# A change to a kernel

A Trainium2 kernel in Tile for eight cores. Each change is traced through the code before it is run; then its result is given, and at the end why.

## The inputs

From the reference program:

~~~python
D_MODEL = 2048
BATCH = 1
SEQ = 256
DEPTH = 2
POOL_WINDOWS = (2, 4, 8, 16)
N_POOL_GROUPS = len(POOL_WINDOWS)
POOL_GROUP_DIM = D_MODEL // N_POOL_GROUPS
HEAD_DIM = 128
N_HEADS = D_MODEL // HEAD_DIM
DILATED_BRANCHES = ((128, 1), (512, 4), (2048, 16))
ATTN_BLOCK = 128
D_FF = 128 * ((8 * D_MODEL // 3 + 127) // 128)
CONV_WIDTH = 3
N_A_LAYERS = DEPTH // 2
N_B_LAYERS = DEPTH - N_A_LAYERS
DEEPNORM_ALPHA = (2.0 * DEPTH) ** 0.25
DEEPNORM_BETA = (8.0 * DEPTH) ** -0.25
LN_EPS = 1e-5
NEG_INF = -1e30
kernel_name = "yoco_pool_dilated_attn_convffn_deepnorm"
_drawn_inputs = setup_float32
def setup_float32(seed: int = 0) -> dict:
    key = jax.random.key(0)
    ks = jax.random.split(key, 20)
    f32 = jnp.float32
    D, G, C, F = D_MODEL, N_POOL_GROUPS, POOL_GROUP_DIM, D_FF
    def nrm(k, shape, scale):
        return jax.random.normal(k, shape, f32) * scale
    return {
        "x": nrm(ks[0], (BATCH, SEQ, D), 1.0),
        "pool_w_in": nrm(ks[1], (N_A_LAYERS, D, D), D ** -0.5),
        "pool_w_grp": nrm(ks[2], (N_A_LAYERS, G, C, C), C ** -0.5),
        "pool_scale": 1.0 + nrm(ks[3], (N_A_LAYERS, D), 0.1),
        "pool_w_out": nrm(ks[4], (N_A_LAYERS, D, D), D ** -0.5 * DEEPNORM_BETA),
        "attn_w_q": nrm(ks[5], (N_B_LAYERS, D, D), D ** -0.5),
        "attn_w_o": nrm(ks[6], (N_B_LAYERS, D, D), D ** -0.5 * DEEPNORM_BETA),
        "shared_w_k": nrm(ks[7], (D, D), D ** -0.5),
        "shared_w_v": nrm(ks[8], (D, D), D ** -0.5 * DEEPNORM_BETA),
        "ffn_w_up": nrm(ks[9], (DEPTH, D, 2 * F), D ** -0.5 * DEEPNORM_BETA),
        "ffn_conv_w": nrm(ks[10], (DEPTH, CONV_WIDTH, 2 * F), CONV_WIDTH ** -0.5),
        "ffn_conv_b": nrm(ks[11], (DEPTH, 2 * F), 0.02),
        "ffn_w_down": nrm(ks[12], (DEPTH, F, D), F ** -0.5 * DEEPNORM_BETA),
        "ln1_g": 1.0 + nrm(ks[13], (DEPTH, D), 0.02),
        "ln1_b": nrm(ks[14], (DEPTH, D), 0.02),
        "ln2_g": 1.0 + nrm(ks[15], (DEPTH, D), 0.02),
        "ln2_b": nrm(ks[16], (DEPTH, D), 0.02),
    }
def setup_float32(seed=0):
    import zlib
    import numpy as np
    out = dict(_drawn_inputs(seed))
    spreads = {}
    factors = {'ffn_conv_b': 8.0}
    for name, (base, spread) in spreads.items():
        noise = np.random.default_rng([zlib.crc32(name.encode()), seed]).standard_normal(out[name].shape)
        drawn = base * np.exp(spread * noise) if base else spread * noise
        out[name] = __import__('jax').numpy.asarray(drawn.astype(out[name].dtype))
    for name, factor in factors.items():
        out[name] = (out[name] * factor).astype(out[name].dtype)
    return out
def setup_inputs():
    return {k: jnp.asarray(v).astype(jnp.bfloat16) for k, v in setup_float32(0).items()}
~~~

## The kernel

This version passes the check below.

~~~python
import numpy as np
import ml_dtypes
from concourse import bass, mybir
from concourse.replica_groups import get_cc_xor_peer_info
BF = mybir.dt.bfloat16
F32 = mybir.dt.float32
I32 = mybir.dt.int32
A = mybir.AluOpType
ACTF = mybir.ActivationFunctionType
ALPHA = float(4.0 ** 0.25)
EPS = 1e-5
FS = 688
NPAIR = 6
GROUPS = [list(range(8))]
def input_shard_spec():
    e8 = ("core_a", "core_b", "hbm")
    g4 = ("core_a", "core_b")
    return {
        "pool_w_in": (None, None, e8),
        "pool_w_grp": (None, g4, None, "hbm"),
        "pool_scale": (None, e8),
        "pool_w_out": (None, e8, None),
        "attn_w_q": (None, None, e8),
        "attn_w_o": (None, e8, None),
        "shared_w_k": (None, e8),
        "shared_w_v": (None, e8),
        "ffn_w_down": (None, e8, None),
    }
def _consts():
    bf = ml_dtypes.bfloat16
    i = np.arange(128)
    ident = np.eye(128)
    sel = (i[:, None] % 16 == np.arange(16)[None, :]).astype(np.float64)
    ones = np.full((128, 128), 1.0 / 2048)
    q, k = i[:, None], i[None, :]
    cd = (q >= k) * (1.0 + ((q - k) % 4 == 0) + ((q - k) % 16 == 0))
    dist = 128 + q - k
    cp = (dist <= 128) * 1.0 + (dist % 4 == 0) + (dist % 16 == 0)
    logc = lambda c: np.where(c > 0, np.log(np.maximum(c, 1.0)), -1e30)
    base = np.concatenate([ident, sel, ones], axis=1).astype(bf)
    masks = np.concatenate([logc(cp), logc(cd)], axis=1).astype(np.float32)
    pools = []
    for w in (2, 4, 8, 16):
        s, t = i[:, None], i[None, :]
        win = (s <= t) & (s > t - w)
        cntA = np.minimum(i + 1, w)
        m0 = win - cntA[None, :] * (s == t)
        m1 = win - w * (s == t)
        mp = ((s - 128) > t - w) * 1.0
        rc = np.stack([1.0 / cntA, np.full(128, 1.0 / w)], axis=1).astype(np.float32)
        mats = np.concatenate([m0, mp, m1], axis=1).astype(bf)
        pools.append(np.concatenate([mats, np.ascontiguousarray(rc).view(bf)], axis=1))
    return base, masks, np.stack(pools)
def kernel(tc, ins, outs):
    nc = tc.nc
    base_np, masks_np, pool_np = _consts()
    base_d = nc.inline_tensor(base_np, name="cbase")
    pool_d = nc.inline_tensor(pool_np, name="cpool")
    masks_d = nc.inline_tensor(masks_np, name="cmask")
    pid = nc.partition_id(engines=[mybir.EngineType.SP, mybir.EngineType.Activation])
    x = ins["x"]
    out = outs[0]
    import contextlib
    es = contextlib.ExitStack()
    with es:
        es.enter_context(tc.manual_schedule(engines={
            mybir.EngineType.PE, mybir.EngineType.Activation, mybir.EngineType.DVE,
            mybir.EngineType.Pool, mybir.EngineType.SP}))
        cst = es.enter_context(tc.sbuf_pool(name="cst", bufs=1))
        wts = es.enter_context(tc.sbuf_pool(name="wts", bufs=1))
        wk = es.enter_context(tc.sbuf_pool(name="wk", bufs=2))
        early_cm = tc.sbuf_pool(name="early", bufs=1)
        early = early_cm.__enter__()
        acc = es.enter_context(tc.psum_pool(name="acc", bufs=6))
        lnp = es.enter_context(tc.psum_pool(name="lnp", bufs=2))
        base = cst.tile([128, base_np.shape[1]], BF, name="base")
        ident = base[:, 0:128]
        sel = base[:, 128:144]
        ones = base[:, 144:272]
        masks = cst.tile([128, 256], F32, name="masks")
        poolm = cst.tile([128, 388], BF, name="poolm")
        rcb = poolm[:, 384:388].bitcast(F32)
        dnr = cst.tile([128, 2048], BF, name="dnr")
        actTs = [cst.tile([128, NPAIR, 128], BF, name=f"actT{h}") for h in range(2)]
        warm = cst.tile([128, 2], F32, name="warm")
        xt = [early.tile([128, 2048], BF, name=f"xt{h}") for h in range(2)]
        xown = [early.tile([16, 2048], BF, name=f"xown{h}") for h in range(2)]
        lnraw = cst.tile([128, 128], BF, name="lnraw")
        scraw = cst.tile([2, 128], BF, name="scraw")
        cvraw = cst.tile([16, FS], BF, name="cvraw")
        w_in = [early.tile([128, 8, 256], BF, name=f"w_in{i}") for i in range(2)]
        w_grp = [early.tile([128, 2, 256], BF, name=f"w_grp{i}") for i in range(2)]
        w_out = [early.tile([128, 2, 1024], BF, name=f"w_out{i}") for i in range(2)]
        hist, gates = [], []
        st = {}
        def dep(d, on):
            tc.add_manual_dep(d.ins, on.ins.name, mybir.DependencyInfo(mybir.DependencyClass.Sync, mybir.DependencyReason.DATA), reason="pace")
        def wdma(o, i):
            d = nc.sync.dma_start(out=o, in_=i)
            if len(hist) >= st.get("win", 3):
                dep(d, hist[-st.get("win", 3)])
            for g in gates:
                dep(d, g)
            gates.clear()
            hist.append(d)
        pending = []
        def pump(n=1000):
            for _ in range(min(n, len(pending))):
                pending.pop(0)()
        def MM(*a, **k):
            st["mm"] = nc.tensor.matmul(*a, **k)
        def pace(n=1):
            if pending:
                gate(st["mm"])
                pump(n)
        def gate(ins_):
            gates.append(ins_)
        grp = pid // 2
        nc.sync.dma_start(out=xt[0][:], in_=x[0, 0:128, :])
        nc.scalar.dma_start(out=poolm[:], in_=pool_d[bass.ds(grp, 1), :, :].rearrange("o p f -> (o p) f"))
        wi_r = ins["pool_w_in"][0].rearrange("(k p) c -> p k c", p=128)
        for i in range(2):
            nc.sync.dma_start(out=w_in[i][:], in_=wi_r[:, 8 * i:8 * i + 8, :])
        nc.scalar.dma_start(out=base[:], in_=base_d[:, :])
        nc.scalar.dma_start(out=scraw[:], in_=ins["pool_scale"][0].rearrange("(k p) -> k p", p=128))
        mine = (pid % 2) * 256
        for i, off in enumerate((mine, 256 - mine)):
            nc.sync.dma_start(out=w_grp[i][:], in_=ins["pool_w_grp"][0, 0, bass.ds(off, 256), :].rearrange("(k p) c -> p k c", p=128))
        wo_r = ins["pool_w_out"][0].rearrange("(k p) c -> p k c", p=128)
        nc.sync.dma_start(out=w_out[0][:], in_=wo_r[:, :, 0:1024])
        cwf = ins["ffn_conv_w"].rearrange("l j f -> (l j) f")
        cb = ins["ffn_conv_b"]
        def load_conv():
            for gv in range(2):
                off = pid * FS + 5504 * gv
                nc.sync.dma_start(out=cvraw[8 * gv:8 * gv + 6, :], in_=cwf[:, bass.ds(off, FS)])
                nc.sync.dma_start(out=cvraw[8 * gv + 6:8 * gv + 8, :], in_=cb[:, bass.ds(off, FS)])
        def load_rest(after):
            d = nc.sync.dma_start(out=w_out[1][:], in_=wo_r[:, :, 1024:2048])
            dep(d, after)
            nc.sync.dma_start(out=xt[1][:], in_=x[0, 128:256, :])
            for h in range(2):
                nc.sync.dma_start(out=xown[h][:], in_=x[0, bass.ds(pid * 16 + 128 * h, 16), :])
            for n, nm in enumerate(("ln1_g", "ln1_b", "ln2_g", "ln2_b")):
                nc.sync.dma_start(out=lnraw[32 * n:32 * n + 32, :], in_=ins[nm].rearrange("l (k p) -> (l k) p", p=128))
            load_conv()
        upw = {}
        dnw = {}
        wide = {}
        def queue_up(l, part):
            src = ins["ffn_w_up"][l].rearrange("(k p) f -> p k f", p=128)
            if part == 0:
                wide[l] = wts.tile([128, 16, 752], BF, name=f"upw{l}", tag="upw", bufs=2)
            w = wide[l]
            def load(gv, off, cn, nk, d0):
                kn = 16 // nk
                for kh in range(nk):
                    def go(kh=kh):
                        ks = slice(kn * kh, kn * kh + kn)
                        s = src[:, ks, bass.ds(pid * FS + 5504 * gv + off, cn)]
                        if d0 is not None:
                            wdma(w[:, ks, d0:d0 + cn], s)
                            return
                        t = wts.tile([128, kn, cn], BF, name=f"up{l}_{gv}_{kh}", tag=f"up_{gv}_{kh}")
                        wdma(t[:], s)
                        for k in range(kn):
                            upw[l, gv, kn * kh + k] = t[:, k, :]
                    pending.append(go)
            if part == 0:
                load(0, 0, 320, 2, 0)
                load(1, 0, 256, 4, None)
            else:
                load(1, 256, 432, 4, 320)
                load(0, 304, 384, 4, None)
        def up_lhs(l, i, gv, k):
            w = wide[l]
            if i == 5:
                return w[:, k, 256:368]
            j = i if i < 2 else i - 2
            if (i < 2) == (gv == 0):
                c = 128 * j if gv == 0 else 368 + 128 * j
                return w[:, k, c:c + 128]
            return upw[l, gv, k][:, 128 * j:128 * j + 128]
        def queue_dn(l):
            src = ins["ffn_w_down"][l]
            def main(c):
                t = wts.tile([128, 5, 512], BF, name=f"dn{l}_{c}", tag=f"dn{c}")
                cs = slice(c * 512, c * 512 + 512)
                wdma(t[:, 0:2, :], src[0:256, cs].rearrange("(k p) c -> p k c", p=128))
                wdma(t[:, 2:5, :], src[304:688, cs].rearrange("(k p) c -> p k c", p=128))
                dnw[l, c] = t
            def rem():
                wdma(dnr[0:48, :], src[256:304, :])
                dnw[l, 4] = dnr
            pending.extend([lambda: main(0), rem, lambda: main(1), lambda: main(2), lambda: main(3)])
        queue_up(0, 0)
        queue_up(0, 1)
        queue_dn(0)
        lnv = cst.tile([128, 128], F32, name="lnv")
        scv = cst.tile([128, 2], F32, name="scv")
        cvv = cst.tile([128, 5, 16], F32, name="cvv")
        cvr = cst.tile([112, 8], F32, name="cvr")
        def prep_params1():
            ps2 = lnp.tile([128, 2], BF, name="ps_prm2", tag="ln")
            nc.tensor.transpose(ps2[:], scraw[:], ident[0:2, 0:2])
            nc.vector.tensor_copy(scv[:], ps2[:])
        def prep_params2():
            ps = lnp.tile([128, 128], BF, name="ps_prm", tag="ln")
            nc.tensor.transpose(ps[:], lnraw[:], ident)
            nc.vector.tensor_copy(lnv[:], ps[:])
        def prep_params3():
            ps3 = lnp.tile([128, 7, 16], BF, name="ps_prm3", tag="ln")
            for i, (c0, n) in enumerate(((0, 128), (128, 128), (304, 128), (432, 128), (560, 128), (256, 64), (192, 112))):
                nc.tensor.transpose(ps3[0:n, i, :], cvraw[:, c0:c0 + n], ident[0:16, 0:16])
            nc.vector.tensor_copy(cvv[:], ps3[:, 0:5, :])
            nc.vector.tensor_copy(cvr[0:64, :], ps3[0:64, 5, 0:8])
            nc.vector.tensor_copy(cvr[64:112, :], ps3[64:112, 6, 8:16])
        def cw(l, gv, j, i):
            c = 3 * l + j
            return cvr[:, c:c + 1] if i == 5 else cvv[:, i, 8 * gv + c:8 * gv + c + 1]
        def cbias(l, gv, i):
            c = 6 + l
            if i == 5:
                return cvr[0:48, c:c + 1] if gv == 0 else cvr[64:112, c:c + 1]
            return cvv[:, i, 8 * gv + c:8 * gv + c + 1]
        resid = {}
        def prep_resid(h):
            ps = lnp.tile([128, 256], F32, name="ps_res", tag="ln")
            for k in range(16):
                MM(ps[:, 16 * k:16 * k + 16], xown[h][:, 128 * k:128 * k + 128], ident[0:16, 0:16], start=True, stop=True)
            r = wk.tile([128, 256], BF, name=f"res{h}", tag=f"res{h}", bufs=1)
            nc.scalar.copy(r[:], ps[:])
            resid[h] = r
        def evac(o, i, n):
            return nc.vector.tensor_copy(o, i) if n % 2 else nc.scalar.copy(o, i)
        side = []
        convs = []
        def flush():
            while convs:
                convs.pop(0)()
        mults, silus = [], []
        def silu():
            while silus:
                silus.pop(0)()
        def mult():
            while mults:
                mults.pop(0)()
        def drip(n=1):
            if st.get("hold"):
                return
            for _ in range(min(n, len(side))):
                side.pop(0)()
        def open_round(items):
            aps, n, rx = [], 0, {}
            for kind, h in items:
                if kind == "px":
                    ts = [wk.tile([128, 2, 128], BF, name=f"peer{h}", tag="peer")]
                elif kind == "ag":
                    ts = [wk.tile([128, 8, 256], BF, name=f"hT{h}", tag=f"hT{h}")]
                elif kind == "rs":
                    ts = [wk.tile([128, c], BF, name=f"recv{h}_{i}", tag=f"recv{h}_{i}", bufs=1) for i, (_, c) in enumerate(PIECE)]
                else:
                    ts = [wk.tile([128, 512], BF, name=f"og{h}_{i}", tag=f"og{h}_{i}", bufs=1) for i in range(4)]
                rx[kind, h] = (ts, n)
                n += len(ts)
                aps += [t[:] for t in ts]
            cm = tc.collective(replica_groups=GROUPS, shared_outs=aps, sems=n)
            cc = cm.__enter__()
            for key, (ts, i) in rx.items():
                st["rx", key] = (ts, cc.sems[i:i + len(ts)])
            st["cm"], st["cc"] = cm, cc
        def close_round():
            st["cm"].__exit__(None, None, None)
        rounds = [[(k, h) for h in range(2) for k in ("rs", e)] for e in ("ag", "ag", "out")]
        def next_round():
            close_round()
            if rounds:
                open_round(rounds.pop(0))
        PIECE = ((0, 1536), (1536, 512))
        def p_xg(h):
            xg = early.tile([128, 16, 128], BF, name=f"xg{h}")
            for k4 in range(4):
                ps = acc.tile([128, 4, 128], F32, name="ps_xg", tag="acc")
                for kk in range(4):
                    k = 4 * k4 + kk
                    sl = slice(128 * k, 128 * k + 128)
                    if h == 0:
                        MM(ps[:, kk, :], xt[0][:, sl], poolm[:, 0:128], start=True, stop=True)
                    else:
                        MM(ps[:, kk, :], xt[0][:, sl], poolm[:, 128:256], start=True, stop=False)
                        MM(ps[:, kk, :], xt[1][:, sl], poolm[:, 256:384], start=False, stop=True)
                evac(xg[:, 4 * k4:4 * k4 + 4, :], ps[:], k4)
            st["xg", h] = xg
        def p_1(h, half):
            xg = st["xg", h]
            if half == 0:
                st["p1", h] = [acc.tile([128, 128], F32, name="ps_p1", tag="acc") for _ in range(2)]
            pss = st["p1", h]
            for k in range(8 * half, 8 * half + 8):
                for c in range(2):
                    MM(pss[c][:], w_in[k // 8][:, k % 8, 128 * c:128 * c + 128], xg[:, k, :], start=(k == 0), stop=(k == 15))
            if half == 0:
                return
            if h == 0:
                load_rest(st["mm"])
            pT = wk.tile([128, 2, 128], BF, name=f"pT{h}", tag="pT")
            nc.scalar.copy(pT[:, 0, :], pss[0][:])
            evac(pT[:, 1, :], pss[1][:], 1 - h)
            cc = st["cc"]
            (peer,), (sem,) = st["rx", ("px", h)]
            for arm in tc.SwitchCoreId([mybir.EngineType.Pool]):
                to = get_cc_xor_peer_info(arm.logical, 1, node_id_4=arm.node_id_4)
                cc.remote_dma(peer[:], pT[:], remote_sem=sem, pid=to.peer_pid, routing_id=to.peer_routing_id, dma_engine_mask=to.peer_dma_mask)
                cc.wait_inc(sem, to.peer_dma_mask.bit_count(), acquire=[peer[:]])
            st["pT", h] = (pT, peer)
        def p_2(h):
            mT = wk.tile([128, 2, 128], BF, name=f"mT{h}", tag="mT")
            ps = [acc.tile([128, 128], F32, name="ps_p2", tag="acc") for _ in range(2)]
            for i in range(2):
                if h == 0 and i == 1:
                    for _ in range(3):
                        junk = acc.tile([128, 512], F32, name="ps_j", tag="acc")
                        MM(junk[:], ident, w_in[0][:, 0:2, :].rearrange("p a b -> p (a b)"), start=True, stop=True)
                for e in range(2):
                    for c in range(2):
                        MM(ps[e][:], w_grp[i][:, c, 128 * e:128 * e + 128], st["pT", h][i][:, c, :], start=(i + c == 0), stop=(i + c == 2))
            nc.scalar.mul(mT[:, 0, :], ps[0][:], scv[:, 0:1])
            if h == 0:
                nc.vector.tensor_scalar(mT[:, 1, :], ps[1][:], scv[:, 1:2], None, A.mult)
            else:
                nc.scalar.mul(mT[:, 1, :], ps[1][:], scv[:, 1:2])
            st["mT", h] = mT
        def new_part(h):
            st["part", h] = [wk.tile([128, c], BF, name=f"part{h}_{i}", tag=f"part{h}_{i}", bufs=1) for i, (_, c) in enumerate(PIECE)]
        def part_out(h, n, ps, sc=None):
            c0, cn, eng = {0: (0, 512, 0), 1: (512, 512, 0 if st.get("dve_busy") else 1), 2: (1024, 512, 0), 3: (1536, 256, 1), 4: (1792, 256, 0)}[n]
            o = st["part", h][n // 3][:, c0 - 1536 * (n // 3):c0 - 1536 * (n // 3) + cn]
            if sc is None:
                evac(o, ps, eng)
            elif eng:
                nc.vector.tensor_scalar(o, ps, sc, None, A.mult)
            else:
                nc.scalar.mul(o, ps, sc)
            if n == 4:
                rs_send(h)
        def cols(n):
            return ((n, 512 * n, 512),) if n < 3 else ((3, 1536, 256), (4, 1792, 256))
        def p_3(h, n):
            if n == 0:
                new_part(h)
            mT = st["mT", h]
            for m, c0, cn in cols(n):
                ps = acc.tile([128, cn], F32, name="ps_p3", tag="acc")
                for e in range(2):
                    MM(ps[:], mT[:, e, :], w_out[n // 2][:, e, c0 - 1024 * (n // 2):c0 - 1024 * (n // 2) + cn], start=(e == 0), stop=(e == 1))
                part_out(h, m, ps[:], rcb[:, h:h + 1])
        def rs_send(h):
            part = st["part", h]
            cc = st["cc"]
            recv, sems = st["rx", ("rs", h)]
            for i in range(2):
                cc.remote_dma_broadcast_einops(recv[i][:], part[i][:], remote_sem=sems[i], rearrange="R (S t) d -> S (R t) d", sizes={"t": 16})
            for i in range(2):
                cc.wait_inc(sems[i], 16, acquire=[recv[i][:]])
            st["recv", h] = recv
        def x_sel(h, act=True):
            recv = st["recv", h]
            y = wk.tile([128, 256], F32, name=f"y{h}", tag=f"y{h}", bufs=1)
            yy = wk.tile([128, 16, 2, 16], BF, name=f"yy{h}", tag=f"yy{h}", bufs=1)
            if act:
                ps = lnp.tile([128, 256], F32, name="ps_y", tag="ln")
            for q, (c0, c) in enumerate(PIECE):
                k0, kn = c0 // 128, c // 128
                if not act:
                    ps = lnp.tile([128, 16 * kn], F32, name="ps_y", tag="ln")
                o0 = 0 if act else k0
                for k in range(k0, k0 + kn):
                    MM(ps[:, 16 * (k - o0):16 * (k - o0) + 16], recv[q][:, 128 * (k - k0):128 * (k - k0) + 128], sel, start=True, stop=True)
                if act and q == 0:
                    continue
                kl = slice(0, 16) if act else slice(k0, k0 + kn)
                sl = slice(16 * kl.start, 16 * kl.stop)
                nc.vector.scalar_tensor_tensor(y[:, sl], resid[h][:, sl], ALPHA, ps[:], A.mult, A.add)
                yv = y[:, sl].rearrange("p (k t) -> p k t", t=16)
                nc.scalar.activation(yy[:, kl, 1, :], yv, ACTF.Square)
                if act:
                    nc.scalar.copy(yy[:, kl, 0, :], yv)
                else:
                    nc.vector.tensor_copy(yy[:, kl, 0, :], yv)
            st["y", h], st["yy", h] = y, yy
        def x_stat(h, lnidx, l, last=False, now=False, rsq=""):
            y, yy = st["y", h], st["yy", h]
            yv = y[:].rearrange("p (k t) -> p k t", t=16)
            sp = lnp.tile([128, 32], F32, name="ps_st", tag="ln")
            for k in range(16):
                MM(sp[:], ones, yy[:, k, :, :].rearrange("p a t -> p (a t)"), start=(k == 0), stop=(k == 15))
            sm = wk.tile([128, 6, 16], F32, name=f"sm{h}", tag=f"sm{h}", bufs=1)
            mu, ve, rs, t0, t1 = (sm[:, i, :] for i in range(5))
            bc = lambda v: v.unsqueeze(1).to_broadcast([128, 16, 16])
            gcol = 64 * lnidx + 16 * l
            g_b = lnv[:, gcol:gcol + 16].unsqueeze(2).to_broadcast([128, 16, 16])
            b_b = lnv[:, gcol + 32:gcol + 48].unsqueeze(2).to_broadcast([128, 16, 16])
            V = nc.vector
            hb = wk.tile([128, 256], BF, name=f"hb{h}", tag=f"hb{h}")
            hbv = hb[:].rearrange("p (k t) -> p k t", t=16)
            def send():
                if last:
                    st["hb", h] = hb
                    return
                cc = st["cc"]
                (hT,), (sem,) = st["rx", ("ag", h)]
                cc.remote_dma_broadcast_einops(hT[:], hb[:], remote_sem=sem, repeat="R p f -> S p R f")
                cc.wait_inc(sem, 16, acquire=[hT[:]])
                st["hT", h] = hT
                if h == 1:
                    next_round()
                resid[h] = hb
            def final():
                st["hbi"] = V.tensor_tensor(hbv, yv, b_b, A.add)
                send()
            head = [
                lambda: V.tensor_copy(mu, sp[:, 0:16]),
                lambda: V.scalar_tensor_tensor(t0, mu, -1.0, mu, A.mult, A.mult),
                lambda: V.scalar_tensor_tensor(ve, sp[:, 16:32], EPS, t0, A.add, A.add)]
            sub = lambda: (nc.gpsimd if rsq == '' else V).tensor_tensor(yv, yv, bc(mu), A.subtract)
            mg = lambda: V.tensor_tensor(yv, yv, g_b, A.mult)
            if rsq == "sqrt":
                side.extend(head + [
                    lambda: nc.scalar.activation(t0, ve, ACTF.Sqrt),
                    sub,
                    lambda: V.reciprocal(rs, t0),
                    mg])
            elif rsq == "ln":
                side.extend(head + [
                    lambda: [nc.scalar.activation(t0, ve, ACTF.Ln), nc.scalar.activation(rs, t0, ACTF.Exp, scale=-0.5), sub()],
                    mg])
            else:
                side.extend(head + [
                    lambda: V.tensor_scalar(rs.bitcast(I32), ve.bitcast(I32), -0.5, float(0x5F3759DF), A.mult, A.add),
                    lambda: V.scalar_tensor_tensor(t0, rs, -0.5, rs, A.mult, A.mult),
                    sub,
                    lambda: V.tensor_tensor(t1, t0, ve, A.mult),
                    lambda: V.scalar_tensor_tensor(rs, t1, 1.5, rs, A.add, A.mult),
                    mg,
                    lambda: V.scalar_tensor_tensor(t0, rs, -0.5, rs, A.mult, A.mult),
                    lambda: V.tensor_tensor(t1, t0, ve, A.mult),
                    lambda: V.scalar_tensor_tensor(rs, t1, 1.5, rs, A.add, A.mult)])
            if last and now:
                drip(99)
                for _ in range(7):
                    junk = acc.tile([128, 512], F32, name="ps_j", tag="acc")
                    MM(junk[:], ident, wo[:, 0, 0:512], start=True, stop=True)
                for q in range(2):
                    kl = slice(8 * q, 8 * q + 8)
                    V.tensor_tensor(yv[:, kl, :], yv[:, kl, :], rs.unsqueeze(1).to_broadcast([128, 8, 16]), A.mult)
                    V.tensor_tensor(hbv[:, kl, :], yv[:, kl, :], b_b[:, kl, :], A.add)
                st["hb", h] = hb
                return
            side.extend([lambda: V.tensor_tensor(yv, yv, bc(rs), A.mult), final])
            drip(99 if now else 4)
        def x_out(h):
            hb = st["hb", h]
            obs = [wk.tile([128, 128], BF, name=f"ob{n}", tag=f"ob{n}") for n in range(2)]
            ogs, sems = st["rx", ("out", h)]
            for n in range(2):
                ps = acc.tile([128, 128], BF, name="ps_out", tag="acc")
                nc.tensor.transpose(ps[:], hb[:, 128 * n:128 * n + 128], ident)
                evac(obs[n][:], ps[:], n)
            cc = st["cc"]
            for n in range(4):
                cc.remote_dma_broadcast_einops(ogs[n][:], obs[n // 2][64 * (n % 2):64 * (n % 2) + 64, :], remote_sem=sems[n], repeat="R (k t) d -> S (R t) (k d)", sizes={"t": 16})
            for n in range(4):
                cc.wait_inc(sems[n], 16, acquire=[ogs[n][:]])
            if h == 1:
                close_round()
            st["og", h] = ogs
        def x_store(h, after=None):
            for n in range(4):
                d = nc.sync.dma_start(out=out[0, 128 * h:128 * h + 128, 512 * n:512 * n + 512], in_=st["og", h][n][:])
                if after is not None:
                    dep(d, after)
        def hk(h, k):
            return st["hT", h][:, :, 16 * k:16 * k + 16]
        ubs = []
        def up_units(l, h, stream=False):
            units = []
            pss = {}
            actT = actTs[h]
            st["act", h] = actT
            ub = ubs[h]
            order = [(i, gv) for gv in range(2) for i in range(2)] + [(i, gv) for i in range(2, 5) for gv in (1, 0)] + [(5, 0)]
            def unit(i, gv, kr=range(16)):
                n, ng = (128, 2) if i < 5 else (112, 1)
                gs = range(ng)
                if i not in pss:
                    pss[i] = acc.tile([n, ng, 128], F32, name="ps_u", tag="acc")
                    if h == 1:
                        nc.vector.tensor_copy(ub[0:n, i, 0:ng, 0:2], ubs[0][0:n, i, 0:ng, 128:130])
                ps = pss[i]
                for k in kr:
                    MM(ps[:, gv, :], up_lhs(l, i, gv, k), hk(h, k), start=(k == 0), stop=(k == 15))
                if kr[-1] != 15:
                    return
                if i < 5 and gv == (0 if i < 2 else 1):
                    drip(2)
                    return
                convs.append(lambda: conv(i, n, gs))
            def conv(i, n, gs):
                ps, ng = pss[i], len(gs)
                tail_ = i == 5
                nc.scalar.copy(ub[0:n, i, 0:ng, 2:130], ps[:])
                cv = wk.tile([128, 2, 128], F32, name="cv", tag="cv", bufs=3)
                for g in gs:
                    if g == 1:
                        nc.scalar.activation(cv[0:n, g, :], ps[:, g, :], ACTF.Identity, bias=cbias(l, 1, i), scale=cw(l, g, 2, i))
                    else:
                        nc.scalar.mul(cv[0:n, g, :], ps[:, g, :], cw(l, g, 2, i))
                silu()
                for j in (1, 0):
                    for g in gs:
                        nc.vector.scalar_tensor_tensor(cv[0:n, g, :], ub[0:n, i, g, j:128 + j], cw(l, g, j, i), cv[0:n, g, :], A.mult, A.add)
                        if j == 1:
                            mult()
                        drip(1)
                sg = wk.tile([128, 128], F32, name="sg", tag="sg", bufs=3)
                gp, vp, vg = (slice(0, 48), slice(64, 112), 0) if i == 5 else (slice(0, 128), slice(0, 128), 1)
                def dosilu():
                    nc.scalar.activation(sg[vp, :], cv[gp, 0, :], ACTF.Silu, bias=cbias(l, 0, i))
                    mults.append(lambda: nc.vector.scalar_tensor_tensor(actT[gp, i, :], cv[vp, vg, :], cbias(l, 1, i), sg[vp, :], A.add, A.mult) if i == 5 else nc.gpsimd.tensor_tensor(actT[gp, i, :], cv[vp, vg, :], sg[vp, :], A.mult))
                silus.append(dosilu)
                if tail_ and not stream:
                    silu()
                    drip(2)
                    mult()
            if stream:
                units = [lambda i=i, gv=gv: unit(i, gv) for i, gv in order[:4]]
                for gv in (1, 0):
                    for kq in range(4):
                        units.append(lambda gv=gv, kq=kq: [unit(i, gv if i < 5 else 0, range(4 * kq, 4 * kq + 4)) for i in (range(2, 5) if gv == 0 else (5, 2, 3, 4))])
                units[-1] = lambda f=units[-1]: [f(), flush(), silu(), mult()]
                return units
            return [lambda i=i, gv=gv: unit(i, gv) for i, gv in order]
        def down_units(l, h):
            pss = {}
            def main(n):
                if n == 0:
                    new_part(h)
                pss[n] = acc.tile([128, 512], F32, name="ps_d", tag="acc")
                for k in range(4):
                    MM(pss[n][:], st["act", h][:, k, :], dnw[l, n][:, k, :], start=(k == 0), stop=False)
            def rem(n):
                MM(pss[n][:], st["act", h][:, 4, :], dnw[l, n][:, 4, :], start=False, stop=False)
                MM(pss[n][:], st["act", h][:, 5, :], dnw[l, 4][:, 512 * n:512 * n + 512], start=False, stop=True)
                part_out(h, n, pss[n][:])
            def full(m):
                _, c0, cn = cols(3)[m]
                ps = acc.tile([128, cn], F32, name="ps_d", tag="acc")
                for k in range(5):
                    MM(ps[:], st["act", h][:, k, :], dnw[l, 3][:, k, c0 - 1536:c0 - 1536 + cn], start=(k == 0), stop=False)
                MM(ps[:], st["act", h][:, 5, :], dnw[l, 4][:, c0:c0 + cn], start=False, stop=True)
                part_out(h, 3 + m, ps[:])
            U = lambda f, n: (lambda: f(n))
            return [U(main, 0), U(main, 1), U(main, 2), U(rem, 0), U(rem, 1), U(rem, 2), U(full, 0), U(full, 1)]
        kT = [None, None]
        vv = [None, None]
        def attn_units(h):
            nk = 128 * (h + 1)
            m0 = 0 if h else 128
            L = {}
            def proj(key, w, hd):
                ps = acc.tile([128, 128], F32, name="ps_" + key, tag="acc")
                for k in range(16):
                    MM(ps[:], w[:, k, 128 * hd:128 * hd + 128], hk(h, k), start=(k == 0), stop=(k == 15))
                return ps
            def q(hd):
                ps = proj("q", wq, hd)
                qT = wk.tile([128, 128], BF, name="qT", tag="qT")
                nc.scalar.mul(qT[:], ps[:], float(128 ** -0.5))
                L["q", hd] = qT
            def kk(hd):
                ps = proj("k", wkk, hd)
                if h == 0:
                    kT[hd] = cst.tile([128, 256], BF, name=f"kT{hd}")
                nc.scalar.copy(kT[hd][:, 128 * h:128 * h + 128], ps[:])
            def v(hd, half):
                if half == 0:
                    L["psv"] = acc.tile([128, 128], F32, name="ps_v", tag="acc")
                ps = L["psv"]
                for k in range(8 * half, 8 * half + 8):
                    MM(ps[:], wv[:, k, 128 * hd:128 * hd + 128], hk(h, k), start=(k == 0), stop=(k == 15))
                if half == 1:
                    L["vT", hd] = wk.tile([128, 128], BF, name="vT", tag="vT")
                    nc.scalar.copy(L["vT", hd][:], ps[:])
            def vt(hd):
                pv = acc.tile([128, 128], BF, name="ps_vt", tag="acc")
                nc.tensor.transpose(pv[:], L["vT", hd][:], ident)
                if hd == 0:
                    vv[h] = cst.tile([128, 256], BF, name=f"v{h}")
                nc.scalar.copy(vv[h][:, 128 * hd:128 * hd + 128], pv[:])
            def sa(hd):
                ps = acc.tile([128, nk], F32, name="ps_s", tag="acc")
                MM(ps[:], L["q", hd][:], kT[hd][:, 0:nk], start=True, stop=True)
                sb = wk.tile([128, 256], F32, name="s", tag="s")
                nc.vector.tensor_tensor(sb[:, 0:nk], ps[:], masks[:, m0:256], A.add)
                sm = wk.tile([128, 4], F32, name="asm", tag="asm")
                nc.vector.tensor_reduce(sm[:, 0:1], sb[:, 0:nk], mybir.AxisListType.X, A.max, negate=True)
                L["s", hd] = (sb, sm)
            def sx(hd):
                sb, sm = L["s", hd]
                nc.scalar.activation(sb[:, 0:nk], sb[:, 0:nk], ACTF.Exp, bias=sm[:, 0:1], accum_out=sm[:, 1:2])
            def sb_(hd):
                sb, sm = L["s", hd]
                nc.vector.reciprocal(sm[:, 2:3], sm[:, 1:2])
                drip(1)
                pb = wk.tile([128, 256], BF, name="pb", tag="pb")
                nc.vector.tensor_scalar(pb[:, 0:nk], sb[:, 0:nk], sm[:, 2:3], None, A.mult)
                L["pb", hd] = pb
            def pt(hd):
                pp = acc.tile([128, 2, 128], BF, name="ps_pt", tag="acc")
                for b in range(h + 1):
                    nc.tensor.transpose(pp[:, b, :], L["pb", hd][:, 128 * b:128 * b + 128], ident)
                pT = wk.tile([128, 2, 128], BF, name="pTT", tag="pTT")
                nc.scalar.copy(pT[:, 0:h + 1, :], pp[:, 0:h + 1, :])
                L["pT", hd] = pT
            def pv_(hd):
                L["oT", hd] = wk.tile([128, 128], BF, name="oT", tag="oT")
                po = acc.tile([128, 128], F32, name="ps_o", tag="acc")
                for b in range(h + 1):
                    MM(po[:], vv[b][:, 128 * hd:128 * hd + 128], L["pT", hd][:, b, :], start=(b == 0), stop=(b == h))
                nc.scalar.copy(L["oT", hd][:], po[:])
            def o(hd, n):
                if hd == 0 and n == 0:
                    new_part(h)
                if hd == 0:
                    L["wo", n] = acc.tile([128, 512], F32, name="ps_wo", tag="acc")
                MM(L["wo", n][:], L["oT", hd][:], wo[:, hd, 512 * n:512 * n + 512], start=(hd == 0), stop=(hd == 1))
                if hd == 1:
                    part_out(h, n, L["wo", n][:])
            def o3():
                for m, c0, cn in cols(3):
                    ps = acc.tile([128, cn], F32, name="ps_wo", tag="acc")
                    for hd in range(2):
                        MM(ps[:], L["oT", hd][:], wo[:, hd, c0:c0 + cn], start=(hd == 0), stop=(hd == 1))
                    part_out(h, m, ps[:])
            F = lambda f, *a: (lambda: f(*a))
            N = lambda: None
            U = [("q0", q, 0), ("k0", kk, 0), ("y", N), ("sa0", sa, 0), ("q1", q, 1), ("sx0", sx, 0), ("st", N), ("k1", kk, 1)]
            if h == 0:
                U += [("sb0", sb_, 0), ("v0a", v, 0, 0), ("sa1", sa, 1), ("d", drip, 4), ("v0b", v, 0, 1), ("sx1", sx, 1), ("v1a", v, 1, 0), ("vt0", vt, 0), ("pt0", pt, 0), ("d", drip, 99), ("sb1", sb_, 1),
                      ("v1b", v, 1, 1), ("pv0", pv_, 0), ("pt1", pt, 1), ("vt1", vt, 1), ("o00", o, 0, 0), ("o01", o, 0, 1), ("pv1", pv_, 1), ("o02", o, 0, 2),
                      ("o10", o, 1, 0), ("o11", o, 1, 1), ("o12", o, 1, 2), ("o3", o3)]
            else:
                U += [("d", drip, 99), ("sb0", sb_, 0), ("v0a", v, 0, 0), ("v0b", v, 0, 1), ("sa1", sa, 1), ("v1a", v, 1, 0), ("vt0", vt, 0), ("pt0", pt, 0), ("v1b", v, 1, 1), ("sx1", sx, 1),
                      ("pv0", pv_, 0), ("vt1", vt, 1), ("sb1", sb_, 1), ("o00", o, 0, 0), ("o01", o, 0, 1), ("o02", o, 0, 2), ("pt1", pt, 1)]
                st["tail"] = {0: [F(pv_, 1)], 1: [F(o, 1, 0), F(o, 1, 1), F(o, 1, 2), F(o3)]}
            return [(u[0], F(u[1], *u[2:])) for u in U]
        def run(units, bg=()):
            bgd = {}
            for i, f in bg:
                bgd.setdefault(i, []).append(f)
            for i, u in enumerate(units):
                if isinstance(u, tuple):
                    i, u = u
                u()
                for f in bgd.get(i, ()):
                    f()
                flush()
        def table(fn):
            nc.scalar.activation(warm[:, 1:2], warm[:, 0:1], fn)
        open_round([("px", 0), ("rs", 0), ("px", 1), ("ag", 0), ("rs", 1), ("ag", 1)])
        nc.vector.memset(warm[:], 1.0)
        nc.gpsimd.memset(dnr[:], 0.0)
        for h in range(2):
            nc.gpsimd.memset(actTs[h][:, 5, :], 0.0)
        table(ACTF.Sqrt)
        p_xg(0)
        p_1(0, 0)
        p_1(0, 1)
        prep_params1()
        p_2(0)
        for n in range(4):
            p_3(0, n)
        gate(st["mm"])
        pump(3)
        p_xg(1)
        prep_resid(0)
        x_sel(0, False)
        p_1(1, 0)
        prep_params2()
        x_stat(0, 0, 0, rsq="sqrt")
        p_1(1, 1)
        gate(st["mm"])
        pump(1)
        drip(99)
        gate(st["hbi"])
        pump(2)
        prep_resid(1)
        p_2(1)
        for n in range(4):
            p_3(1, n)
        gate(st["mm"])
        pump()
        prep_params3()
        early_cm.__exit__(None, None, None)
        late = es.enter_context(tc.sbuf_pool(name="late", bufs=1, reuse_waits="tile"))
        wq = late.tile([128, 16, 256], BF, name="wq")
        wkk = late.tile([128, 16, 256], BF, name="wkk")
        wv = late.tile([128, 16, 256], BF, name="wv")
        wo = late.tile([128, 2, 2048], BF, name="wo")
        for h in range(2):
            ub = late.tile([128, NPAIR, 2, 130], F32, name=f"ub{h}")
            ubs.append(ub)
        nc.vector.memset(ubs[0][:, :, :, 0:2], 0.0)
        wdma(masks[:], masks_d[:, :])
        for t, src in ((wq, ins["attn_w_q"][0]), (wkk, ins["shared_w_k"]), (wv, ins["shared_w_v"]), (wo, ins["attn_w_o"][0])):
            r = src.rearrange("(k p) c -> p k c", p=128)
            nk_ = r.shape[1] // 2
            for i in range(2):
                pending.append(lambda t=t, r=r, i=i, nk_=nk_: wdma(t[:, nk_ * i:nk_ * i + nk_, :], r[:, nk_ * i:nk_ * i + nk_, :]))
        def hold(v):
            st["hold"] = v
        def paced(*idx):
            return [(i, pace) for i in idx]
        ua = up_units(0, 0, True)
        ub1 = up_units(0, 1)
        run(ua[:9], [(1, lambda: x_sel(1, False)), (2, lambda: x_stat(1, 0, 0, now=True, rsq="sqrt")), (2, lambda: table(ACTF.Silu))])
        run(ub1[:2] + ua[9:11] + ub1[2:3] + ua[11:])
        run(ub1[3:6], paced(0))
        run(down_units(0, 0))
        queue_up(1, 0)
        run(ub1[6:], paced(0, 0, 1, 2, 3) + [(1, lambda: x_sel(0, False)), (2, lambda: x_stat(0, 1, 0))])
        drip(99)
        queue_up(1, 1)
        nc.scalar.preload_act_table_set("natural_log_exp_and_others")
        st["dve_busy"] = True
        run(down_units(0, 1))
        st["dve_busy"] = False
        queue_dn(1)
        run(attn_units(0), paced("q0", "q0", "k0", "pv0", "o00") + [("y", lambda: x_sel(1, False)), ("st", lambda: x_stat(1, 1, 0, rsq="ln"))])
        run(attn_units(1), paced("q0", "q0", "k0", "q1", "k1", "v1b", "v1b", "o00", "o01", "o02") + [("y", lambda: x_sel(0, False)), ("st", lambda: x_stat(0, 0, 1, rsq="ln"))])
        tail = [(i, f) for i, fs in st["tail"].items() for f in fs]
        run(up_units(1, 0), tail + [(2, lambda: table(ACTF.Silu))] + paced(0, 4, 5, 6, 7, 8) + [(5, lambda: x_sel(1)), (7, lambda: x_stat(1, 0, 1)), (9, lambda: hold(True))])
        hold(False)
        drip(99)
        pump()
        st["dve_busy"] = True
        run(down_units(1, 0))
        st["dve_busy"] = False
        run(up_units(1, 1), [(2, lambda: x_sel(0)), (4, lambda: x_stat(0, 1, 1, True)), (8, lambda: hold(True))])
        hold(False)
        drip(99)
        run(down_units(1, 1), [(0, lambda: x_out(0)), (0, lambda: table(ACTF.Sqrt))])
        x_sel(1, False)
        x_store(0, st["mm"])
        x_stat(1, 1, 1, True, now=True, rsq="sqrt")
        x_out(1)
        x_store(1)
~~~

## The check

Each version is built for the chip and then run in the instruction-level simulator with its race detector on. The run must end, and the outputs must be finite and agree with the reference within bounds. A version can fail by a data race, a semaphore race, a deadlock, NaN or inf, wrong values, a read of memory that it has not written, or a refusal by the build. The simulator fills memory that was never written with NaN and refuses most reads of bytes that still belong to an earlier tile. Tile gives a tile its slot at its first write; tiles of one tag take their slots in the order in which the code first writes them, while other ready work may be reordered; a deadlock over slots is found when the kernel is built. The race detector takes semaphore waits and drains, with what follows from them, as order. Queue order serves between TensorE's matmuls and transposes, except in the row-tile case below; on another engine it does not order a compute instruction's write after an earlier compute instruction's read, whatever the distance. It also counts as data races, when nothing orders them, two engines on one PSUM bank and 32-partition quadrant, reads included; two matmuls from different row tiles of one tiling mode into one bank and quadrant; and two Pool instructions in which different Q7 cores both read or both write the same 16 partitions, the cores being counted from each operand's start partition. A wait on an engine's compute instruction covers its earlier compute instructions. Most reads of SBUF or PSUM bytes last written under another tensor's name are refused, padding included.

## Change 1, to the kernel above

~~~diff
--- before.py
+++ after.py
@@ -258,7 +258,7 @@
                 elif kind == "ag":
                     ts = [wk.tile([128, 8, 256], BF, name=f"hT{h}", tag=f"hT{h}")]
                 elif kind == "rs":
-                    ts = [wk.tile([128, c], BF, name=f"recv{h}_{i}", tag=f"recv{h}_{i}", bufs=1) for i, (_, c) in enumerate(PIECE)]
+                    ts = [wk.tile([128, c], BF, name=f"recv{h}_{i}", tag=f"recv{h}_{i}", bufs=1 + h) for i, (_, c) in enumerate(PIECE)]
                 else:
                     ts = [wk.tile([128, 512], BF, name=f"og{h}_{i}", tag=f"og{h}_{i}", bufs=1) for i in range(4)]
                 rx[kind, h] = (ts, n)
@@ -271,11 +271,11 @@
             st["cm"], st["cc"] = cm, cc
         def close_round():
             st["cm"].__exit__(None, None, None)
-        rounds = [[(k, h) for h in range(2) for k in ("rs", e)] for e in ("ag", "ag", "out")]
+        rounds = [[("ag", 1), ("rs", 0), (e, 0), ("rs", 1)] for e in ("ag", "ag", "out")]
+        rounds[-1].append(("out", 1))
         def next_round():
             close_round()
-            if rounds:
-                open_round(rounds.pop(0))
+            open_round(rounds.pop(0))
         PIECE = ((0, 1536), (1536, 512))
         def p_xg(h):
             xg = early.tile([128, 16, 128], BF, name=f"xg{h}")
@@ -363,6 +363,8 @@
             for i in range(2):
                 cc.wait_inc(sems[i], 16, acquire=[recv[i][:]])
             st["recv", h] = recv
+            if h == 1 and rounds:
+                next_round()
         def x_sel(h, act=True):
             recv = st["recv", h]
             y = wk.tile([128, 256], F32, name=f"y{h}", tag=f"y{h}", bufs=1)
@@ -412,8 +414,6 @@
                 cc.remote_dma_broadcast_einops(hT[:], hb[:], remote_sem=sem, repeat="R p f -> S p R f")
                 cc.wait_inc(sem, 16, acquire=[hT[:]])
                 st["hT", h] = hT
-                if h == 1:
-                    next_round()
                 resid[h] = hb
             def final():
                 st["hbi"] = V.tensor_tensor(hbv, yv, b_b, A.add)
@@ -667,7 +667,7 @@
                 flush()
         def table(fn):
             nc.scalar.activation(warm[:, 1:2], warm[:, 0:1], fn)
-        open_round([("px", 0), ("rs", 0), ("px", 1), ("ag", 0), ("rs", 1), ("ag", 1)])
+        open_round([("px", 0), ("rs", 0), ("px", 1), ("ag", 0), ("rs", 1)])
         nc.vector.memset(warm[:], 1.0)
         nc.gpsimd.memset(dnr[:], 0.0)
         for h in range(2):
@@ -726,20 +726,20 @@
         run(ua[:9], [(1, lambda: x_sel(1, False)), (2, lambda: x_stat(1, 0, 0, now=True, rsq="sqrt")), (2, lambda: table(ACTF.Silu))])
         run(ub1[:2] + ua[9:11] + ub1[2:3] + ua[11:])
         run(ub1[3:6], paced(0))
-        run(down_units(0, 0))
+        run(down_units(0, 0), paced(7))
         queue_up(1, 0)
-        run(ub1[6:], paced(0, 0, 1, 2, 3) + [(1, lambda: x_sel(0, False)), (2, lambda: x_stat(0, 1, 0))])
+        run(ub1[6:], paced(0, 1, 2, 3) + [(1, lambda: x_sel(0, False)), (2, lambda: x_stat(0, 1, 0))])
         drip(99)
         queue_up(1, 1)
         nc.scalar.preload_act_table_set("natural_log_exp_and_others")
         st["dve_busy"] = True
-        run(down_units(0, 1))
+        run(down_units(0, 1), paced(7))
         st["dve_busy"] = False
         queue_dn(1)
-        run(attn_units(0), paced("q0", "q0", "k0", "pv0", "o00") + [("y", lambda: x_sel(1, False)), ("st", lambda: x_stat(1, 1, 0, rsq="ln"))])
-        run(attn_units(1), paced("q0", "q0", "k0", "q1", "k1", "v1b", "v1b", "o00", "o01", "o02") + [("y", lambda: x_sel(0, False)), ("st", lambda: x_stat(0, 0, 1, rsq="ln"))])
+        run(attn_units(0), paced("q0", "k0", "q1", "v1b", "pv0") + [("y", lambda: x_sel(1, False)), ("st", lambda: x_stat(1, 1, 0, rsq="ln"))])
+        run(attn_units(1), paced("q0", "q0", "q0", "q1", "k1", "v0a", "v1a", "v1b", "pv0", "o00") + [("y", lambda: x_sel(0, False)), ("st", lambda: x_stat(0, 0, 1, rsq="ln"))])
         tail = [(i, f) for i, fs in st["tail"].items() for f in fs]
-        run(up_units(1, 0), tail + [(2, lambda: table(ACTF.Silu))] + paced(0, 4, 5, 6, 7, 8) + [(5, lambda: x_sel(1)), (7, lambda: x_stat(1, 0, 1)), (9, lambda: hold(True))])
+        run(up_units(1, 0), tail + [(2, lambda: table(ACTF.Silu))] + paced(3, 4, 5, 6, 7) + [(5, lambda: x_sel(1)), (7, lambda: x_stat(1, 0, 1)), (9, lambda: hold(True))])
         hold(False)
         drip(99)
         pump()
~~~

### Trace

1. The diff, in order.
- `open_round`: tags `recv1_0` and `recv1_1` go from one slot to two (`bufs=1 + h`). `recv0_*` stays at one.
- `rounds`: three lists of `ag1, rs0, e0, rs1`, the last also with `out1`. `next_round` loses its emptiness test.
- `rs_send`: for h = 1, `next_round()` runs if rounds remain.
- `send` in `x_stat`: its `next_round()` goes.
- First `open_round`: `("ag", 1)` goes.
- Schedule: `pace` points move in seven `run` calls.

2. Do the rounds still cover each transfer?
- Round 1 (px0, rs0, px1, ag0, rs1): ag0 is sent by `x_stat(0, 0, 0)`, emptied by `drip(99)` before `p_2(1)`. rs1 is sent in `p_3(1, 3)`, and then round 2 opens.
- Round 2: ag1 in `x_stat(1, 0, 0, now=True)`, rs0 in `down_units(0, 0)`, ag0 in `x_stat(0, 1, 0)` emptied by `drip(99)`, rs1 at the end of `down_units(0, 1)`.
- Round 3: ag1 inside attention 0, emptied at `("d", drip, 4)`; rs0 in its `o3`; ag0 inside attention 1; rs1 in the tail's `F(o3)` at index 1 of `up_units(1, 0)`.
- Round 4: ag1, rs0, out0, rs1, out1.

`rounds` holds 3, 2, 1 and 0 entries at the four `rs_send(1)` calls, so the fourth skips `next_round` by `if h == 1 and rounds`. No pop meets an empty list. `x_out(1)` closes round 4.

3. Can an early open overwrite a live buffer? `recv1` is the risk, because `x_sel(1)` runs after the new round opens. `st["recv", h] = recv` is set before `next_round`, so `x_sel(1)` reads the old tile. Rounds 1 to 4 use slots 0, 1, 0, 1. Round 3 takes slot 0, last read by `x_sel(1)` in the `ua` run; round 4 takes slot 1, read in attention 0. Both reads are earlier in the code. `recv0` with one slot: its `x_sel(0)` comes before `rs_send(1)` in each of rounds 1, 2 and 3. The two slots are what the early open needs.

4. `hT`. `hT0` of round 3 takes round 1's slot, read by `ua`, which is done before `down_units(0, 1)`. `hT1` first appears in round 2; round 4's takes that slot, read by `ub1`, done long before. Does opening a round need a later reader? No slot in these lists does, so no slot cycle shows. In `send`, `cc` and `rx` are looked up when the lambda runs, hence in the new round.

5. The pace points, as counts. After the early `pump()`, `pending` gets 8 late halves (`wq`, `wkk`, `wv`, `wo`). Before attention 0: 1 in `ub1[3:6]`, 1 in `down_units(0, 0)`, 4 in `ub1[6:]`, 1 in `down_units(0, 1)`, that is 7 items, so `wq`, `wkk`, `wv` and the first `wo` half are issued. The first `q0` pace issues item 8, the second `wo` half, before `o00` and `o10` read it. Attention 0 ends at 12, attention 1 at 22, and `up_units(1, 0)` adds 5 to reach 27 = 8 + 6 + 8 + 5.

`upw[1, ...]` is complete at item 22, before `up_units(1, 0)` indexes it; `dnw` is complete at 27. Single-slot tags `up_*` are rewritten from item 11 on, after `ub1` ended; `dn*` and `dnr` from item 23, after `down_units(0, 1)`. All keys (`v0a`, `v1a`, `pv0`) exist in the unit lists. These moves close.

6. Space. `recv1` grows by 3072 + 1024 = 4096 bytes per partition, so the total is added up. The Trainium skill's SBUF page gives 224 KiB active and about 208 KiB usable after the 16 KiB descriptor scratch: 212992 bytes.

`cst`: base 544, masks 1024, poolm 776, dnr 4096, actT 3072, warm 8, lnraw 256, scraw 256, cvraw 1376, lnv 512, scv 8, cvv 320, cvr 32, kT 1024, v 1024: 14328.

`wts`: upw 16·752·2 = 24064 in two slots, 48128; `up_1_*` 4·2048 = 8192; `up_0_*` 4·3072 = 12288; dn 4·5120 = 20480: 89088.

7. `wk` (two slots by default): res 1024, peer 1024, hT 4·4096 = 16384, recv0 4096, recv1 8192 (new), og 8192, pT 1024, mT 1024, part 8192, y 2048, yy 2048, sm 768, hb 2048, ob 1024, cv 3·1024 = 3072, sg 3·512 = 1536, qT 512, vT 512, s 2048, asm 32, pb 1024, pTT 1024, oT 512. Sum: 67360. The old sum was 63264.

`late`: wq, wkk, wv 3·8192 = 24576; wo 8192; ub 2·6240 = 12480: 45248. `early` is 43008, so the `late` phase is the larger. `cst`, `wts` and `wk` stay open to the end through `es`, so they stand beside `late`.

8. Totals before padding: old 14328 + 89088 + 63264 + 45248 = 211928, which is about 1,000 bytes below about 208 KiB. That agrees with the passing version. New: 216024, which is about 3,000 bytes above. Does any slot fall out of the count? Each two-slot tag of `wk` counts with both slots, recv1 included, and og is already single. Do `early` and `late` leave slack? `late` already reuses `early`'s space, and only one is counted. Padding only adds. What could save the change is a usable size above 208 KiB; the printed lines set none, and the old total sits just under that figure.

9. Other rules: the diff adds no compute instruction, PSUM tile or new operand. `acc` with six banks and `lnp` with two are unchanged.

10. Weighing. The ordering, slot reuse, round contents and pace counts all close. What remains is the SBUF total, about 3 KB over the usable size with `late` open. That would be met at build, on every schedule, as a lack of space. The remaining doubt is the exact usable size, given only as about 208 KiB. Forecast: the build refuses the kernel for space.

Verdict before the run: the build refuses it (chance of passing: 25 in 100).

### Result

The version was refused by the build.

~~~text
ValueError: Not enough space for pool "early" with 42 kb per partition, max_allocated=0 in MemoryType.SB. There was 40.96875 kb per partition left
Pool allocated at kernel.py:82
~~~

## Trying a fix

Step 8 found it: recv1's extra 4096 bytes leave 40.96875 kb (41952 bytes) against 42 kb (43008) for `early`. `late` needs 45248, so 3296 must go. Attention scratch in the slots of `cv`, `sg` and `mT` returns 2048 + 1024 + 1024 and keeps both recv1 slots.

~~~diff
--- before.py
+++ after.py
@@ -601,5 +601,5 @@
                 ps = acc.tile([128, nk], F32, name="ps_s", tag="acc")
                 MM(ps[:], L["q", hd][:], kT[hd][:, 0:nk], start=True, stop=True)
-                sb = wk.tile([128, 256], F32, name="s", tag="s")
+                sb = wk.tile([128, 256], F32, name="s", tag="cv", bufs=3)
                 nc.vector.tensor_tensor(sb[:, 0:nk], ps[:], masks[:, m0:256], A.add)
                 sm = wk.tile([128, 4], F32, name="asm", tag="asm")
@@ -613,5 +613,5 @@
                 nc.vector.reciprocal(sm[:, 2:3], sm[:, 1:2])
                 drip(1)
-                pb = wk.tile([128, 256], BF, name="pb", tag="pb")
+                pb = wk.tile([128, 256], BF, name="pb", tag="sg", bufs=3)
                 nc.vector.tensor_scalar(pb[:, 0:nk], sb[:, 0:nk], sm[:, 2:3], None, A.mult)
                 L["pb", hd] = pb
@@ -620,5 +620,5 @@
                 for b in range(h + 1):
                     nc.tensor.transpose(pp[:, b, :], L["pb", hd][:, 128 * b:128 * b + 128], ident)
-                pT = wk.tile([128, 2, 128], BF, name="pTT", tag="pTT")
+                pT = wk.tile([128, 2, 128], BF, name="pTT", tag="mT")
                 nc.scalar.copy(pT[:, 0:h + 1, :], pp[:, 0:h + 1, :])
                 L["pT", hd] = pT
~~~

The patch frees 4096 bytes, leaving 46048 for `early` (43008) and `late` (45248), as before the change. Slot sizes match. Every `cv` and `sg` reader is issued before attention, every `s` and `pb` reader before the next convolution, and `mT` ends before `late`, so no slot cycle shows. The risk is a fault in the early rounds that the refusal hid, such as their 13 semaphores. A pass is likely. Chance of passing: 83 in 100.

The patched version passed the check.

The run confirms that the space now suffices; the patched version was not run on a chip. The patch cures the fault, and both `recv1` slots stay. The first `s`, `pb` and `pTT` tiles now wait for earlier users. No run tested the hunks separately. The forecast's "Every `cv` and `sg` reader" holds for level 0 alone, and 13 semaphores belong to round 4, not "the early rounds". Sharing the `part` tags across h, untried, would also free 4096 bytes.

## Why change 1 failed

The rule comes from the message: a pool must fit in the space left beside the pools that are open. `wk` stays open to the end, so its added bytes press on `early` and on `late` alike. One slot for each `recv1` tag protected the kernel before the change: 46048 bytes remained, 800 more than `late` needs. The build stopped at `early`, which is opened before `late`.

On a chip. The build refuses this version, so no program exists and nothing reaches a chip.

The trace in hindsight. The trace forecast the refusal rightly, by the byte sums of steps 6 to 8, and the sums recount correctly.

Step 1 is false in "seven `run` calls": the diff moves pace points in six. Step 5 is false in that `o00` reads the second `wo` half: `wo[:, hd, ...]` with `hd` 0 is in the first half, and only the `hd` 1 reads, such as `o10`, need item 8. Step 10's "about 3 KB over the usable size with `late` open" holds, but that is the second shortage: the refusal came at `early`, 1056 bytes short. The trace's own sums already gave 170776 + 43008 = 213784, which is about 1,000 above about 212,800, but `early` was dropped as the smaller pool.

The open doubt over the usable size is settled as far as the case needs: 41952 bytes remained where the unpadded sums give about 42,100. Otherwise the round, slot and pace checks of steps 2 to 5 agree with the code, and the pass of the patched version, which leaves those lines alone, bears them out.

To carry over. When a change raises `bufs` in a pool that stays open, add the new bytes to every pool that stands beside it and compare each phase with the space left, starting with the one opened first.
